# A change to a kernel

A Trainium2 kernel in raw Bass. Each change is traced through the code before it is run; then its result is given, and at the end why.

## The inputs

From the reference program:

~~~python
D_MODEL = 1024
BATCH = 1
SEQ = 512
DEPTH = 1
DEC_BATCH = 8
DEC_SEQ = 8
PAST_LEN = 4096
PAGE_SIZE = 128
PLE_DIM = 256
MIX_WIDTH = D_MODEL
MLSTM_WIDTH = MIX_WIDTH // 2
MLSTM_HEADS = 4
MLSTM_DH = MLSTM_WIDTH // MLSTM_HEADS
MLSTM_CHUNK = 64
POOL_WIDTH = MIX_WIDTH - MLSTM_WIDTH
POOL_WINDOWS = (2, 4, 8, 16)
POOL_GROUPS = len(POOL_WINDOWS)
POOL_GDIM = POOL_WIDTH // POOL_GROUPS
POOL_BUF = max(POOL_WINDOWS) - 1
IN_COLS = 4 * MLSTM_WIDTH + 2 * MLSTM_HEADS + POOL_WIDTH
N_EXPERTS = 64
TOP_K = 8
N_EXPERT_GROUPS = 8
TOPK_GROUPS = 4
EXPERT_FF = 256
SHARED_FF = 256
ROUTED_SCALE = 2.5
MOE_BLOCK = 1024
NORM_EPS = 1e-6
kernel_name = "hymba_mlstm_pool_moe_ple_step"
~~~

The reference program's inputs, by name, type and shape:

~~~text
x_prompt: float32 [1, 512, 1024]
x_sample: float32 [8, 8, 1024]
p_prompt: float32 [1, 1, 512, 256]
p_sample: float32 [1, 8, 8, 256]
state_C: float32 [1, 8, 4, 128, 128]
state_n: float32 [1, 8, 4, 128]
state_m: float32 [1, 8, 4]
state_pool: float32 [1, 8, 15, 512]
norm_mix_g: float32 [1, 1024]
w_in: float32 [1, 1024, 2568]
b_igate: float32 [1, 4]
b_fgate: float32 [1, 4]
head_norm_g: float32 [1, 512]
w_pool: float32 [1, 4, 128, 128]
pool_scale: float32 [1, 512]
w_out: float32 [1, 1024, 1024]
norm_ffn_g: float32 [1, 1024]
router_w: float32 [1, 1024, 64]
router_bias: float32 [1, 64]
ex_w1: float32 [1, 64, 1024, 256]
ex_w3: float32 [1, 64, 1024, 256]
ex_w2: float32 [1, 64, 256, 1024]
sh_w1: float32 [1, 1024, 256]
sh_w3: float32 [1, 1024, 256]
sh_w2: float32 [1, 256, 1024]
norm_ple_g: float32 [1, 1024]
w_ple_gate: float32 [1, 1024, 1024]
w_ple_proj: float32 [1, 256, 1024]
final_norm_g: float32 [1024]
~~~

## The kernel

This version passes the check below. Parts that the changes do not touch are left out, as marked.

~~~python
from contextlib import ExitStack
import concourse.bass as bass
from concourse import mybir
F32 = mybir.dt.float32
I32 = mybir.dt.int32
BF16 = mybir.dt.bfloat16
ALU = mybir.AluOpType
ACT = mybir.ActivationFunctionType
AX = mybir.AxisListType
P = 128
EPS = 1e-6
NEG = -1e30
# ... lines 13 to 15 left out
def psum_groups(NT, H, KH):
# ... lines 17 to 29 left out
    for h in range(H):
        g += [(("S", h, j), "v") for j in range(4)]
# ... lines 32 to 52 left out
    g += [(("shT", 1), "s"), (("ord",), "v"), (("sh", 2), "s"), (("pk", 0), "v"), (("shT", 4), "s")]
    g += [(("pT", i), "s") for i in range(NT)]
    g += [(("pk", 1), "v"), (("sh", 3), "s"), (("shT", 2), "s"), (("pk", 2), "v"), (("shT", 3), "s")]
# ... lines 56 to 65 left out
def tail_order(NT):
    return [NT - 1] + list(range(NT - 1))
def expert_steps(kinds):
    steps, p = [], 0
    for kind in kinds:
        if kind == "S":
            steps.append(("S", (p,), 0))
            p += 1
        elif kind == "Q":
            steps.append(("Q", (p, p + 1), 0))
# ... lines 76 to 80 left out
def decoder_step(nc, x_prompt, x_sample, p_prompt, p_sample, state_C, state_n, state_m, state_pool,
# ... lines 82 to 86 left out
    _, SEQ, DM = x_prompt.shape
    NB, DS, _ = x_sample.shape
    H = state_C.shape[2]
    NE = ex_w1.shape[1]
# ... lines 91 to 93 left out
    NP_ = SEQ // P
    NT = NP_ + 1
# ... lines 96 to 99 left out
    KT = DM // P
# ... lines 101 to 111 left out
    HALF = expert_steps("SPPPQPPPSQQ")
    HS = len(HALF)
    HP = NE // 2
    STEPS = 2 * HS
    DEPTH = 6
# ... lines 117 to 120 left out
    for n, (_, places, _) in enumerate(HALF):
        for p in places:
            ENDS[p] = n
    REFILL = {n: [] for n in range(HS)}
    holds = {HOMES[p]: p for p in range(5)}
    for p in range(5, HP + 5):
        was = holds[HOMES[p % HP]]
        REFILL[ENDS[was]].append(p)
        holds[HOMES[p % HP]] = p if p < HP else p - HP
    assert sorted(ENDS) == list(range(HP)) and sum(map(len, REFILL.values())) == HP
# ... lines 131 to 136 stand in the diff
    BLK = [0]
    for j in range(NP_):
        BLK.append(BLK[-1] + SEQ - P * j)
    ctx = ExitStack()
    with ctx:
        def sb(name, shape, dt=F32):
            return ctx.enter_context(nc.sbuf_tensor(name, shape, dt))
        def sem(name):
            return ctx.enter_context(nc.semaphore(name))
# ... lines 146 to 163 left out
        before = sb("before", [P, P], BF16)
        onesb = sb("onesb", [P, P], BF16)
        onesf = sb("onesf", [P, P])
        iotaf = sb("iotaf", [P, P])
        iotaq = sb("iotaq", [P, 4])
        iotam, iotar = sb("iotam", [P, 3]), sb("iotar", [P, 2])
# ... lines 170 to 191 left out
        def carve(phase, n, at=None):
            if at is None:
                at = used[phase]
                used[phase] += n
                assert used[phase] <= ARENA
            return arena[:, at:at + n], at
        def mx(n):
            return carve("mixer", n)[0]
        def ex(n):
            return carve("experts", n)[0]
        def over(at, n):
            return carve("mixer", n, at)[0]
# ... lines 204 to 232 left out
        a_row, M_row, m_row = (mx(T)[0:H, :] for _ in range(3))
# ... lines 234 to 260 left out
        homes = [ex(WORDS + 2 * DM) for _ in range(2)]
# ... lines 262 to 266 left out
        NC = 5 * NT
        xgT_raw, xgT_at = carve("experts", 2 * DM)
        xgT = [xgT_raw[:, DM * k:DM * k + DM].rearrange("p (c t) -> p c t", t=P) for k in range(2)]
        np_w = ex(NE)[0:1, :]
        ex(2 * K * DM - TE * NC - used["experts"])
        table = ex(TE * NC).rearrange("p (e c) -> p e c", c=NC)
        tmod = table[:, :, 0:NT]
        tquo = table[:, :, NT:2 * NT]
        tpick = table[:, :, 2 * NT:NC].bitcast(BF16).rearrange("p e (i c) -> p e i c", c=6)
        xg = [ex(DM) for _ in range(2)]
        lower = ex(NG * NG).rearrange("p (a b) -> p a b", b=NG)
        top = ex(NT * K).rearrange("p (i k) -> p i k", k=K)
        ids, key_col, rank_col = (ex(1)[0:NE, :] for _ in range(3))
        revs = ex(NE)[0:NE, :]
        sh_at = anat_at - 2 * KT * FF
        assert used["experts"] <= sh_at and sh_at >= nb_at + H * DE
        og = [arena[:, sh_at + DM * k:sh_at + DM * k + DM] for k in range(2)]
        sw13 = arena[:, sh_at:anat_at].rearrange("p (w c f) -> p w c f", w=2, f=FF)
        ex(anat_at - used["experts"])
        hs = ex(FF)
        hh = ex(FF)
        hu = ex(FF)
        hT = ex(2 * P).rearrange("p (c t) -> p c t", t=P)
        cols = [ex(NC) for _ in range(2)]
        match32 = [ex(NT * P // 2).bitcast(BF16).rearrange("p (i q j) -> p i q j", q=4, j=32) for _ in range(2)]
        inq = [ex(NT * 4).rearrange("p (i a) -> p i a", a=4) for _ in range(2)]
        valq = [ex(NT * 4 * 6 // 2).bitcast(BF16).rearrange("p (i a c) -> p i a c", a=4, c=6) for _ in range(2)]
        picked = ex(4 * 6).rearrange("p (a c) -> p a c", c=6)
# ... lines 295 to 303 stand in the diff
        selb = ex(NT * NE // 2).bitcast(BF16).rearrange("p (i e) -> p i e", e=NE)
        sc_, bi_, t1_ = (g_a[:, NT * NE * k:NT * NE * (k + 1)].rearrange("p (i e) -> p i e", e=NE) for k in range(3))
        rbias = g_a[:, 3 * NT * NE:3 * NT * NE + NE]
        sw2 = arena[:, sh_at + 2 * DM:sh_at + 4 * DM].rearrange("p (c n) -> p c n", n=DM)
        ptile = mixpj[:, 0:NT * PLE].rearrange("p (i n) -> p i n", n=PLE)
# ... lines 309 to 313 left out
        assert sel_at + 3 * NT * NE + 8 * NT * NG <= 2 * DM and KT * (T + NE) <= NT * DM
        assert xgT_at + sel_at >= v_at and xgT_at + 2 * DM <= nb_at and NT * PLE <= WORDS
# ... lines 316 to 327 left out
        place32 = [c[:, 0:NT] for c in cols]
        placeq = [c[:, NT:2 * NT] for c in cols]
        pick6 = [c[:, 2 * NT:NC].bitcast(BF16).rearrange("p (i c) -> p i c", i=NT) for c in cols]
# ... lines 331 to 339 left out
        yrow = [sb(f"yrow{k}", [P, 1], I32) for k in range(DEPTH)]
        outrow = [sb(f"outrow{k}", [P, 1], I32) for k in range(2)]
# ... lines 342 to 344 left out
        bank = [ctx.enter_context(nc.psum_tensor(f"bank{k}", [P, 512], F32)) for k in range(8)]
# ... lines 346 to 353 left out
        filled = sem("filled")
# ... lines 355 to 368 left out
        s_sh, s_sh2, s_p, s_rt = sem("s_sh"), sem("s_sh2"), sem("s_p"), sem("s_rt")
# ... lines 370 to 379 left out
        s_colx, s_inqx = sem("s_colx"), sem("s_inqx")
        s_gather = [sem("s_gather0"), sem("s_gather1")]
        s_scatter = [sem("s_scatter0"), sem("s_scatter1")]
        (s_cols, s_inq, s_onehot, s_index, s_picked, s_gate, s_h, s_xgT, s_out1, s_silu, s_hT, s_out0,
         s_psel, s_mm1, s_pht, s_mm2) = (sem(n) for n in (
             "s_cols", "s_inq", "s_onehot", "s_index", "s_picked", "s_gate", "s_h", "s_xgT", "s_out1", "s_silu",
             "s_hT", "s_out0", "s_psel", "s_mm1", "s_pht", "s_mm2"))
# ... lines 387 to 394 left out
        AT = {key: n for n, (key, _) in enumerate(GROUPS)}
# ... lines 396 to 399 left out
        def free_bank(pe, *key):
# ... lines 401 to 404 left out
            return bank[g % 8]
        def full_bank(eng, *key):
            eng.wait_ge(filled, AT[key] + 1)
            return bank[AT[key] % 8]
# ... lines 409 to 414 left out
        def drain(e, ins, *key):
            progress[e] += 1
            assert ORD[key] == (e, progress[e]), (key, ORD[key], progress[e])
            ins.then_inc(drained[e], 1)
# ... lines 419 to 422 left out
        def chunk(name):
            return ring[:, CH.index(name) % 2, :]
        def chunk_in(eng, name):
            c = CH.index(name)
            eng.wait_ge(s_ring[c % 2], 16 * (c // 2 + 1))
        def kind(j):
            return HALF[j % HS][0]
        def shares(j):
            return kind(j) != "S"
        def places(j):
# ... lines 433 to 438 stand in the diff
            return HOMES[p % HP]
        def loads_before(p):
# ... lines 441 to 453 stand in the diff
        @block.sync
        def _(sp):
            xin = [x_prompt[0, P * i:P * i + P, :] for i in range(NP_)] + [x_sample.rearrange("b t d -> (b t) d")]
            sp.dma_start(x[:, 0, :], xin[0]).then_inc(s_x[0], 16)
            sp.dma_start(g1_row[:, :], norm_mix_g[0].rearrange("(c p) -> c p", p=P)).then_inc(s_ga, 16)
# ... lines 459 to 464 left out
            def load_chunk(name):
                c = CH.index(name)
# ... lines 467 to 549 left out
            def load13(k, e):
                for w, src in enumerate((ex_w1, ex_w3)):
                    sp.dma_start(w13[k][:, w],
                                 src[0, bass.ds(e, 1)].rearrange("a (p c) f -> p (a c) f", c=KT)).then_inc(s_w13[k], 16)
            def load2(k, e):
                sp.dma_start(w2s[k], ex_w2[0, bass.ds(e, 1)].rearrange("a (p c) n -> p (a c) n", c=2)
                             ).then_inc(s_w2[k], 16)
            def expert(m):
                return sp.value_load(order[0:1, bass.ds(m, 1)], min_val=0, max_val=NE - 1)
# ... lines 559 to 576 left out
            e, f = expert(3), expert(4)
# ... lines 578 to 583 left out
            sp.dma_start(sw2, sh_w2[0].rearrange("(c p) n -> p c n", p=P)).then_inc(s_sh2, 16)
            sp.wait_ge(s_np, 1)
            passes = sp.value_load(np_i[0:1, 0:1], min_val=1, max_val=PASSES)
            def half_pass(done, place, stop):
                e = {}
                for n in range(HS + 1):
                    now = [p for p in REFILL[n] if p < stop] if n < HS else []
                    then = [p for p in REFILL[n - 1] if p < stop] if n else []
                    for p in now:
                        e[p] = expert(place(p))
                    if now:
                        sp.wait_ge(s_mm1, done + (n + 1))
                    for p in now:
                        load13(HOMES[p % HP], e[p])
                    if then:
                        sp.wait_ge(s_mm2, done + n)
                    for p in then:
                        load2(HOMES[p % HP], e[p])
# ... lines 602 to 612 stand in the diff
            sp.wait_ge(s_mm2, more * STEPS + (max(final[0], final[1]) + 1))
            load_chunk("gt0")
            sp.wait_ge(s_mm2, more * STEPS + STEPS)
            sp.dma_start(g_b[:, :], bc(final_norm_g)).then_inc(s_gb, 16)
            for b in range(2):
                sp.wait_ge(s_scatter[b], passes * (STEPS // 2 * 16) + 16)
# ... lines 619 to 634 left out
            for n in range(2):
                half = slice(512 * n, 512 * n + 512)
                sp.wait_ge(s_y, NT + n)
                sp.dma_start(yout[TAIL[-1]][:, half], x[:, TAIL[-1], half]).then_inc(s_yo[0], 16)
# ... lines 639 to 641 left out
        def _(pool):
# ... lines 643 to 710 left out
            pool.tensor_copy(iotaf[:, :], iotai)
            for c in range(4):
                pool.memset(iotaq[:, c:c + 1], float(c))
            for c in range(3):
                pool.memset(iotam[:, c:c + 1], float(c))
            for c in range(2):
                pool.memset(iotar[:, c:c + 1], float(c))
# ... lines 718 to 733 left out
            for b in range(2):
                pool.dma_start(y_dram[K * T + b:K * T + b + 1, 0:P], onesf[0:1, :]).then_inc(s_scatter[b], 16)
            for g in range(H):
# ... lines 737 to 741 left out
                at = 0
                for k in range(g + 1):
                    w = 1 << k
                    dst = wsum[:, k % 2, :]
                    at += w
                    ins = pool.tensor_tensor(dst[:, at:EXT], src[:, at:EXT], src[:, at - w:EXT - w], ALU.add)
# ... lines 748 to 762 left out
            pool.tensor_tensor(Ds, Ds, bd.unsqueeze(1).to_broadcast([NS, H, NS]), ALU.mult).then_inc(s_msks, 1)
            def root(n, r, i0, i1):
                pool.wait_ge(s_var, n + 1)
                nh = neg_half[0:r, :].unsqueeze(2).to_broadcast([r, i1 - i0, H])
# ... lines 767 to 793 left out
            for what, ps, _ in HALF:
                if what != "P":
                    for p in ps:
                        pool.memset(np_w[:, p:NE:HP], 4.0 / LANES[what])
            pool.tensor_copy(tpick[:, :, :, 0], partf[:, :].unsqueeze(1).to_broadcast([P, TE, NT]))
            pool.tensor_copy(tpick[:, :, :, 1], tilef[:, :].unsqueeze(1).to_broadcast([P, TE, NT]))
            pool.memset(xg[0], 0.0)
            link(pool.memset(xg[1], 0.0))
            RANKS = {"S": FIXED - 1, "P": FIXED + 1, "Q": NE - HP // 16 * 6}
            in_half = {"S": 2, "P": 24, "Q": 6}
            count = {"S": 0, "P": 0, "Q": 0}
            ranks = rank_i.rearrange("p (h q) -> p h q", h=2)
            for what, ps, n in HALF:
                if n == 0:
                    run = 4 if what == "P" else len(ps)
                    at = min(ps)
                    ins = pool.iota(ranks[:, :, at:at + run], pattern=[[in_half[what], 2], [1, run]],
                                    base=RANKS[what] + count[what], channel_multiplier=0)
                    count[what] += run
            assert count == in_half
# ... lines 814 to 818 left out
            pool.tensor_copy(rank_row, rank_i)
# ... lines 820 to 837 left out
            def gather(at, j):
                b, k = j % 2, depth(j)
                pool.wait_ge(s_index, at)
                wait_on_its_own()
                for a in range(4):
                    pool.indirect_dma_start(xg[b][:, 256 * a:256 * a + 256], None, xs_quarter,
                                            bass.IndirectOffsetOnAxis(slot[k][:, a:a + 1], 0),
# ... lines 845 to 850 left out
            with pool.Fori(0, passes, 1) as r:
                def scatter(base, j):
                    b = (j + 1) % 2
                    pool.wait_ge(s_out0, base + j)
                    pool.wait_ge(s_out1, base + j)
                    wait_on_its_own()
                    pool.indirect_dma_start(y_dram, bass.IndirectOffsetOnAxis(outrow[b][:, 0:1], 0),
                                            og[b], None, bounds_check=K * T - 1, oob_is_err=False
                                            ).then_inc(s_scatter[b], 16)
                def step(base, j, first=False):
                    pool.wait_ge(s_xgT, base + (j + 1))
                    gather(base + (j + 3), j + 2)
                    if not first:
                        scatter(base, j)
                for j in range(STEPS):
                    step(r * STEPS, j, j == 0)
                scatter(r * STEPS, STEPS)
            pool.wait_ge(s_xgT, passes * STEPS + 2)
# ... lines 869 to 881 left out
        def _(act):
# ... lines 883 to 1020 left out
            with act.Fori(0, passes, 1) as r:
                def out(base, half, j):
                    b = (j + 1) % 2
                    act.wait_ge(s_mm2, base + j)
                    act.wait_ge(s_scatter[b], half + (j + 1) // 2 * 16)
                    act.copy(og[b][:, 0:512], bank[5][:, :]).then_inc(s_out0, 1)
                def step(base, half, j, first=False):
                    act.wait_ge(s_mm1, base + (j + 1))
                    act.activation(hs, bank[2][:, 0:FF], ACT.Silu).then_inc(s_silu, 1)
                    if not first:
                        out(base, half, j)
                    act.wait_ge(s_pht, base + (j + 1))
                    act.copy(hT, bank[4][:, 0:2 * P].rearrange("p (c t) -> p c t", t=P)).then_inc(s_hT, 1)
                for j in range(STEPS):
                    step(r * STEPS, r * (STEPS * 8), j, j == 0)
                out(r * STEPS, r * (STEPS * 8), STEPS)
# ... lines 1037 to 1045 left out
            def gates(a, n):
# ... lines 1047 to 1053 left out
                half = rstd[0:r, i:i + 1]
                if i == NP_:
                    act.activation(dst[:, 0:512], b[0:r, :], ACT.Tanh, scale=half)
                    ins = act.activation(dst[:, 512:DM], b[r:2 * r, :], ACT.Tanh, scale=half)
                else:
                    ins = act.activation(dst[:, 512 * n:512 * n + 512], b[0:r, :], ACT.Tanh, scale=half)
# ... lines 1060 to 1068 left out
            def final_square_half(n, acc):
                i = TAIL[NT - 1]
                half = slice(512 * n, 512 * n + 512)
                act.wait_ge(s_x3, NT + n)
                act.activation(junk[:, half], x[:, i, half], ACT.Square, accum_out=acc[:, i:i + 1]).then_inc(s_sqf, 1)
# ... lines 1074 to 1096 left out
        def _(dve):
# ... lines 1098 to 1123 left out
            for i in range(NT):
                r = ROWS[i]
                for n in range(2):
                    b = full_bank(dve, "x1T", i, n)
                    drain("v", dve.tensor_tensor(
                        xT[:, 4 * n:4 * n + 4, tok(i)], b[:, :].rearrange("p (c t) -> p c t", t=P)[:, :, 0:r],
                        g1[:, 4 * n:4 * n + 4].unsqueeze(2).to_broadcast([P, 4, r]), ALU.mult), "x1T", i, n)
# ... lines 1131 to 1155 left out
            m0b = m0row.unsqueeze(2).to_broadcast([H, NB, DS])
# ... lines 1157 to 1232 left out
            for h in range(H):
# ... lines 1234 to 1242 left out
                for j in range(NP_):
                    b = full_bank(dve, "S", h, j)
                    dve.wait_ge(s_msk, NP_ * h + j + 1)
                    drain("v", dve.tensor_tensor(PT[:, BLK[j]:BLK[j + 1]], b[:, 0:SEQ - P * j],
                                                 D[:, BLK[j]:BLK[j + 1]], ALU.mult), "S", h, j)
                wait_drained(dve, "S", h, NP_ - 1)
# ... lines 1249 to 1263 left out
            def weighted_k(h):
# ... lines 1265 to 1267 left out
                drain("v", dve.tensor_tensor(kw[:, h % 2], b[:, :].rearrange("p (j d) -> p j d", d=P),
                                             wcol[:, :, h:h + 1].to_broadcast([P, NP_, P]), ALU.mult), "kn", h)
            def state_v(h):
                if h:
                    after(dve, "C", h - 1, 2)
                dve.tensor_tensor(Vb[0:NS], v[0:NS, NP_, h, :].unsqueeze(1).to_broadcast([NS, NB, DE]),
                                  Ds[:, h, DS - 1:NS:DS].unsqueeze(2).to_broadcast([NS, NB, DE]), ALU.mult
# ... lines 1275 to 1284 left out
            def head_out(i):
# ... lines 1286 to 1290 left out
                link(dve.tensor_tensor(hb.rearrange("p (h d) -> p h d", d=P), (nb[:, i] if i < NP_ else nbs)[:, :, 0:P],
                                       fac[0:r, 5, i, :].unsqueeze(2).to_broadcast([r, H, P]), ALU.mult))
                dve.scalar_tensor_tensor(out=hb, in0=so[0:r, i, :], scalar=1.0, in1=hb, op0=ALU.add, op1=ALU.mult
                                         ).then_inc(s_ha, 1)
            def turn_ha(i):
                b = full_bank(dve, "haT", i)
                r = ROWS[i]
                drain("v", dve.tensor_tensor(
                    mixT[:, 0:H, tok(i)], b[:, :].rearrange("p (h t) -> p h t", t=P)[:, :, 0:r],
                    hn_g.unsqueeze(2).to_broadcast([P, H, r]), ALU.mult), "haT", i)
# ... lines 1301 to 1323 left out
            for k in range(2):
# ... lines 1325 to 1327 left out
                dve.tensor_tensor(Ds[:, hh2, :], ms[0:NS, :, 0:NS],
                                  anat[0:NS, 0, NP_, hh2].unsqueeze(2).to_broadcast([NS, 2, NS]), ALU.subtract)
# ... lines 1330 to 1396 left out
            def choose_groups(q):
                def spread(t):
                    return flat(t).unsqueeze(2).to_broadcast([P, q.n * NG, NG])
# ... lines 1400 to 1403 left out
                link(dve.tensor_tensor(q.bi, q.sc, rbias.unsqueeze(1).to_broadcast([P, q.n, NE]), ALU.add))
                link(dve.tensor_reduce(flat(q.g[0]), by_group(q.bi), AX.X, ALU.max))
                link(dve.tensor_tensor(by_group(q.t1), by_group(q.bi), spread(q.g[0]), ALU.is_equal))
# ... lines 1407 to 1414 left out
                for i in range(q.n):
                    s = q.g[3][:, i, :]
                    row_a = s.unsqueeze(2).to_broadcast([P, NG, NG])
                    row_b = s.unsqueeze(1).to_broadcast([P, NG, NG])
                    dve.tensor_tensor(q.t1[:, i, :].rearrange("p (a b) -> p a b", b=NG), row_b, row_a, ALU.is_gt)
                    dve.tensor_tensor(q.t2[:, i, :].rearrange("p (a b) -> p a b", b=NG), row_b, row_a, ALU.is_equal)
                link(dve.memset(small[0:1, 30:31], 0.0))
                low = lower.rearrange("p a b -> p (a b)").unsqueeze(1).to_broadcast([P, q.n, NE])
# ... lines 1423 to 1442 left out
            def weigh(q):
                link(dve.tensor_reduce(q.g[7][:, :, 0], q.gt, AX.X, ALU.add))
                link(dve.reciprocal(q.g[7][:, :, 1], q.g[7][:, :, 0]))
                link(dve.tensor_tensor(q.gt, q.gt, q.g[7][:, :, 1:2].to_broadcast([P, q.n, NE]), ALU.mult))
# ... lines 1447 to 1470 left out
            link(dve.scalar_tensor_tensor(out=keys, in0=count, scalar=float(NE), in1=revs, op0=ALU.mult, op1=ALU.add))
            link(dve.tensor_tensor(hits, keys, ident[0:NE, 0:NE], ALU.mult))
            link(dve.tensor_reduce(key_col, hits, AX.X, ALU.add))
            link(dve.tensor_scalar(hits, keys, key_col, None, ALU.is_gt))
            link(dve.tensor_reduce(rank_col, hits, AX.X, ALU.add))
            dve.tensor_scalar(hits, rank_row, rank_col, None, ALU.is_equal).then_inc(s_order, 1)
# ... lines 1477 to 1485 left out
            link(dve.tensor_copy(tmod[:, 0:NE, :].rearrange("p e i -> p i e"), quo_i))
            b = full_bank(dve, "ord")
            dve.tensor_scalar(order[0:1, 0:NE], b[0:1, 0:NE], 0.25, None, ALU.add).then_inc(s_order, 1)
            drain("v", dve.tensor_scalar(np_k[:, :], b[0:1, NE:2 * NE], 0.25, None, ALU.add), "ord")
# ... lines 1490 to 1504 stand in the diff
                dve.tensor_tensor(match32[b].rearrange("p i q j -> p i (q j)"),
# ... lines 1506 to 1537 stand in the diff
                dve.wait_ge(s_token, at)
                dve.tensor_scalar(slot[k][:, :], token[k % 2][:, :], 0.5, quarter[:, 0:1], ALU.mult, ALU.add
                                  ).then_inc(s_index, 1)
                dve.wait_ge(s_picked, at)
                dve.tensor_reduce(rowf[k % 2][:, :], picked[:, :, 0:3], AX.XY, ALU.add).then_inc(s_gate, 1)
                done(dve.tensor_reduce(gate[k][:, :], picked[:, :, 3:6], AX.XY, ALU.add))
# ... lines 1544 to 1563 stand in the diff
            link(dve.tensor_reduce(np_f[0:1, 3:4], np_c[:, :], AX.X, ALU.max))
            link(dve.tensor_tensor(np_f[0:1, 0:1], np_f[0:1, 0:1], np_f[0:1, 3:4], ALU.max))
            link(dve.tensor_scalar(np_f[0:1, 1:2], np_f[0:1, 0:1], -0.5, 1.0 / P, ALU.add, ALU.mult))
            link(dve.tensor_scalar(np_c[:, 0:PASSES - 1], iotaf[0:1, 1:PASSES], np_f[0:1, 1:2], None, ALU.is_lt))
            link(dve.tensor_reduce(np_f[0:1, 2:3], np_c[:, 0:PASSES - 1], AX.X, ALU.add))
            dve.tensor_copy(np_i[0:1, 1:2], np_f[0:1, 2:3])
            dve.tensor_scalar(np_i[0:1, 0:1], np_f[0:1, 2:3], 1.0, None, ALU.add).then_inc(s_np, 1)
# ... lines 1571 to 1579 stand in the diff
                row = table[:, bass.ds(heads[k], 1), :]
                dve.tensor_copy(table[:, NE + k:NE + k + 1, 0:NT], row[:, :, 0:NT])
                dve.tensor_scalar(table[:, NE + k:NE + k + 1, NT:2 * NT], row[:, :, NT:2 * NT],
                                  (-4.0, -3.0, -3.0, -3.0, -3.0, -3.0)[k], None, ALU.add)
                dve.tensor_copy(table[:, NE + k:NE + k + 1, 2 * NT:NC], row[:, :, 2 * NT:NC])
# ... lines 1585 to 1595 stand in the diff
                    b = bank[Y_BANKS[n % 3]]
                    if n == 0:
                        parts = [(x[0:NS, NP_, 0:512], b[0:NS, :]), (x[0:NS, NP_, 512:DM], b[NS:2 * NS, :])]
                    else:
                        c = 512 * ((n - 1) % 2)
                        parts = [(x[:, (n - 1) // 2, c:c + 512], b[:, :])]
                    for into, y in parts:
                        ins = dve.scalar_tensor_tensor(out=into, in0=y, scalar=in_first[0:y.shape[0], :], in1=into,
                                                       op0=ALU.mult, op1=ALU.add)
                    ins.then_inc(s_yd, 1)
                def step(base, half, rows, mixed, ys, j, first=False):
                    dve.wait_ge(s_silu, base + (j + 1))
# ... lines 1608 to 1627 stand in the diff
                dve.tensor_scalar(iotar[:, :], iotar[:, :], 2.0, None, ALU.add).then_inc(s_place, 1)
                dve.wait_ge(s_yd, r * NY + NY)
                dve.memset(in_first, 0.0).then_inc(s_place, 1)
                dve.wait_ge(s_place, r * 4 + 4)
            dve.wait_ge(s_gather[0], passes * (STEPS * 32) + 64)
            dve.wait_ge(s_gather[1], passes * (STEPS * 32) + 64)
            dve.wait_ge(s_xgT, passes * STEPS + 2)
# ... lines 1635 to 1652 left out
            def x3t(a):
# ... lines 1654 to 1656 left out
                drain("v", dve.tensor_tensor(
                    xT[:, 0:4, tok(i)], b[:, :].rearrange("p (c t) -> p c t", t=P)[:, :, 0:r],
                    g3[:, 0:4].unsqueeze(2).to_broadcast([P, 4, r]), ALU.mult), "x3T", i, 0)
# ... lines 1660 to 1668 left out
            def embed_half(n):
                i = TAIL[NT - 1]
                half = slice(512 * n, 512 * n + 512)
                wait_drained(dve, "gt", i, n)
                g = gsig[(NT - 1) % 2][:, half]
                link(dve.scalar_tensor_tensor(out=g, in0=g, scalar=1.0, in1=proj[:, i, half], op0=ALU.add,
                                              op1=ALU.mult))
                dve.scalar_tensor_tensor(out=x[:, i, half], in0=g, scalar=0.5, in1=x[:, i, half], op0=ALU.mult,
                                         op1=ALU.add).then_inc(s_x3, 1)
            def final_half(n):
                i = TAIL[NT - 1]
                half = slice(512 * n, 512 * n + 512)
                dve.scalar_tensor_tensor(out=x[:, i, half], in0=x[:, i, half], scalar=rstdf[:, i:i + 1],
                                         in1=g_b[:, half], op0=ALU.mult, op1=ALU.mult).then_inc(s_y, 1)
# ... lines 1683 to 1709 left out
        def _(pe):
# ... lines 1711 to 1803 left out
            for h in range(H):
                for j in range(NP_):
                    b = free_bank(pe, "S", h, j)
# ... lines 1807 to 1811 left out
                wait_drained(pe, "S", h, NP_ - 1)
                for i in range(NP_):
                    b = free_bank(pe, "num", h, i)
                    for j in range(i + 1):
                        at = BLK[j] + P * (i - j)
                        ins = pe.matmul(b[:, 0:DE], PT[:, at:at + P], v[:, j, h, :], start=(j == 0), stop=(j == i))
# ... lines 1818 to 1873 left out
            def first(i, c0=0, c1=KT):
# ... lines 1875 to 1884 left out
            def turn_h(i):
                r = ROWS[i]
                pe.wait_ge(s_hsh, SHARED_ORDER.index(i) + 1)
# ... lines 1888 to 1958 left out
            first(0, 0, 3)
            router(3)
            first(0, 3, 5)
            turn_x(4)
            first(0, 5, KT)
            router(4)
            first(1)
            turn_h(0)
            first(NP_)
# ... lines 1968 to 1976 left out
            turn_h(1)
            first(2, 0, 4)
            pe.wait_ge(s_order, 1)
            b = free_bank(pe, "ord")
# ... lines 1981 to 2009 stand in the diff
            for i in range(NT):
                r = ROWS[i]
                b = free_bank(pe, "pT", i)
                for c in range(2):
                    ins = pe.transpose(b[:, P * c:P * c + r], ptile[0:r, i, P * c:P * c + P], ident[0:r, 0:r])
                ins.then_inc(filled, 1)
            first(3, 0, 2)
            first_pick(1)
            first(3, 2, KT)
# ... lines 2019 to 2023 left out
            for key, _ in GROUPS[AT["shT", 3] - 7:AT["shT", 3] + 1]:
                wait_drained(pe, *key)
            with pe.Fori(0, passes, 1) as r:
                def lanes(j):
                    n = P * LANES[kind(j)] // 4
                    return (slice(0, n), slice(n, P)) if shares(j) else (slice(0, P),)
                def in_lanes(b, j, lhs, rhs, start, stop):
                    if kind(j) != "P":
                        for t, p in zip(lanes(j), places(j)):
                            ins = pe.matmul(b[t, :], lhs[:, t], rhs(home(p)), start=start, stop=stop)
                        return ins
                    own, common = places(j)
                    for lane in range(4):
                        t = slice(LANE * lane, LANE * lane + LANE)
                        ins = pe.matmul(b[t, :], lhs[:, t], rhs(home(own if lane < 3 else common)), start=start,
                                        stop=stop)
                    return ins
                def mm2(base, r, j):
                    pe.wait_ge(s_hT, base + (j + 1))
                    for p in places(j):
                        pe.wait_ge(s_w2[home(p)], r * (LOADS[home(p)] * 32) + (loads_before(p) * 16 + 16))
                    for half in range(2):
                        n = slice(512 * half, 512 * half + 512)
                        for c in range(2):
                            ins = in_lanes(bank[5 + half], j, hT[:, c], lambda k: w2s[k][:, c, n], c == 0, c == 1)
                    ins.then_inc(s_mm2, 1)
# ... lines 2050 to 2055 stand in the diff
                        two_lanes(b, lambda c: h[:, c], lambda c: sw2[:, c, 0:512], lambda c: sw2[:, c, 512:DM], 512, 2
                                  ).then_inc(s_yf, 1)
                        return
                    h, at = hTs[(n - 1) // 2], 512 * ((n - 1) % 2)
# ... lines 2060 to 2065 stand in the diff
                    for c in range(KT):
                        wc = 2 * (c % 4) + c // 4
# ... lines 2068 to 2081 stand in the diff
                    for c in range(2):
                        ins = pe.transpose(bank[4][:, P * c:P * c + P], hh[:, c:FF:2], ident[:, :])
                    ins.then_inc(s_pht, 1)
                for j in range(STEPS):
                    step(r * STEPS, r, j)
                pe.wait_ge(s_out1, r * STEPS + (STEPS - 1))
                mm2(r * STEPS, r, STEPS - 1)
# ... lines 2089 to 2102 left out
            def leave_loop(k):
                if k == 5:
                    pe.wait_ge(s_out0, passes * STEPS)
                if k == 6:
                    pe.wait_ge(s_out1, passes * STEPS)
                if k == 7:
                    pe.wait_ge(s_gate, passes * STEPS + 3)
# ... lines 2110 to 2118 left out
            def gate_part(i, n, c0, c1):
                r = ROWS[i]
                w = chunk(f"gt{n}").rearrange("p (c n) -> p c n", n=512)
                for c in range(c0, c1):
                    ins = pe.matmul(bank[AT["gt", i, n] % 8][0:r, :], xT[:, c, tok(i)], w[:, c, :], start=(c == 0),
# ... lines 2124 to 2137 left out
            pe.wait_ge(s_yd, passes * NY)
# ... lines 2139 to 2170 left out
def kernel(**inputs):
# ... lines 2172 to 2177 left out
    for name in _INS:
        a = _np.ascontiguousarray(inputs[name])
        arrays[f"in_{name}"] = a
        args.append(nc.dram_tensor(f"in_{name}", a.shape, _mybir.dt.from_np(a.dtype), kind="ExternalInput").ap())
    depth, batch = inputs["p_prompt"].shape[:2]
    heads, dh = inputs["state_n"].shape[2:]
# ... lines 2184 to 2186 left out
    for b in (batch, nb):
        shapes += [(depth, b, heads, dh, dh), (depth, b, heads, dh), (depth, b, heads), (depth, b, rows, width)]
    for name, shape in zip(_OUTS, shapes):
        args.append(nc.dram_tensor(f"out_{name}", shape, _mybir.dt.float32, kind="ExternalOutput").ap())
# ... lines 2191 to 2193 left out
~~~

## The check

Each version is built for the chip and then run in the instruction-level simulator with its race detector on. The run must end, and the outputs must be finite and agree with the reference within bounds. A version can fail by a data race, a semaphore race, a deadlock, NaN or inf, wrong values, a read of memory that it has not written, or a refusal by the build. The simulator fills memory that was never written with NaN and refuses most reads of bytes that still belong to an earlier tile.

## Change 1, to the kernel above

~~~diff
--- before.py
+++ after.py
@@ -131,6 +131,8 @@
     LANES = {"S": 4, "P": 3, "Q": 2}
     SHARED_ORDER = [0, 1, NP_, 2, 3]
     NY = 2 * NP_ + 1
+    SECOND = {10: (0, 1, 2), 21: (3,), 22: (4, 5), 33: (6, 7, 8)}
+    assert [n for j in sorted(SECOND) for n in SECOND[j]] == list(range(NY))
     TE = NE + 7
     assert (SEQ, NS, DM, H, NE, FF, PLE, R) == (512, 64, 1024, 4, 64, 256, 256, 15)
     STORES = 1 + 1 + NB + 2 + 1 + NB + 2
@@ -295,9 +297,11 @@
         colsx = ex(NC)
         matchx_raw = ex(NT * P // 2)
         matchx = matchx_raw.bitcast(BF16).rearrange("p (i q j) -> p i q j", q=4, j=32)
-        inqx = ex(NT * 2).rearrange("p (i a) -> p i a", a=2)
-        valqx = ex(NT * 2 * 6 // 2).bitcast(BF16).rearrange("p (i a c) -> p i a c", a=2, c=6)
-        rank_row, keys, hits = (ex(NE)[0:NE, :] for _ in range(3))
+        rank_row, keys = (ex(NE)[0:NE, :] for _ in range(2))
+        hits_raw = ex(NE)
+        hits = hits_raw[0:NE, :]
+        inqx = hits_raw[:, 0:NT * 3].rearrange("p (i a) -> p i a", a=3)
+        valqx = hits_raw[:, NT * 3:NT * 3 + NT * 3 * 6 // 2].bitcast(BF16).rearrange("p (i a c) -> p i a c", a=3, c=6)
         np_k, np_c = keys[0:1, :].bitcast(I32), rank_row[0:1, :]
         rank_i, rev_i = (matchx_raw[0:NE, NE * k:NE * k + NE].bitcast(I32) for k in range(2))
         id_i = matchx_raw[0:NE, 2 * NE:2 * NE + 1].bitcast(I32)
@@ -433,6 +437,8 @@
             return [HP * (j // HS) + p for p in HALF[j % HS][1]]
         def turn_of(j):
             return HALF[j % HS][2]
+        def joins(j):
+            return kind(j) == "Q" or (kind(j) == "P" and turn_of(j) == 0)
         def depth(j):
             return j % STEPS % DEPTH
         def home(p):
@@ -441,13 +447,9 @@
             q = p % HP
             return p // HP * LOADS[home(p)] + HOMES[0:q].count(home(p))
         Y_BANKS = (0, 1, 3)
-        def second_groups(j):
-            if j > NP_:
-                return []
-            return [2 * j - 1, 2 * j] if j else [0]
         SHARED = [0]
         for j in range(2 * STEPS):
-            SHARED.append(SHARED[-1] + shares(j))
+            SHARED.append(SHARED[-1] + joins(j))
         def bc(dram_row, n=P):
             return dram_row.partition_broadcast(n)
         block = ctx.enter_context(nc.Block())
@@ -602,11 +604,11 @@
             with sp.Fori(0, passes * 2 - 1) as h:
                 half_pass(h * HS, lambda p: sp.snap((h * HP + p) % NE), HP + 5)
             more = sp.value_load(np_i[0:1, 1:2], min_val=0, max_val=PASSES - 1)
-            sp.wait_ge(s_mm1, more * STEPS + HS)
+            half_pass(more * STEPS + HS, lambda p: HP + p, HP)
+            sp.wait_ge(s_mm1, more * STEPS + (max(SECOND) + 1))
             for n in range(2):
                 sp.dma_start(w_pj[:, :, n], w_ple_proj[0, :, 512 * n:512 * n + 512].rearrange("(c p) n -> p c n", p=P)
                              ).then_inc(s_pj, 16)
-            half_pass(more * STEPS + HS, lambda p: HP + p, HP)
             final = {HOMES[p]: ENDS[p] + HS for p in range(HP)}
             sp.wait_ge(s_mm1, more * STEPS + (final[0] + 1))
             load_chunk("gt1")
@@ -1490,15 +1492,9 @@
             dve.wait_ge(s_split, 2)
             def expert(m):
                 return dve.value_load(order[0:1, bass.ds(m, 1)], min_val=0, max_val=NE + AHEAD - 1)
-            def one_hot_shared(at, n, b, e0, e1, j):
-                w = LANES[kind(j)]
-                wx = 4 - w
-                lanes = iotam[:, :] if w == 3 else iotar[:, :]
-                lanes_x = iotam[:, turn_of(j):turn_of(j) + 1] if w == 3 else iotar[:, :]
-                dve.tensor_copy(cols[b], table[:, bass.ds(e0, 1), :].rearrange("p a c -> p (a c)")
+            def one_hot(at, b, e, w, lanes):
+                dve.tensor_copy(cols[b], table[:, bass.ds(e, 1), :].rearrange("p a c -> p (a c)")
                                 ).then_inc(s_cols, 1)
-                dve.tensor_copy(colsx, table[:, bass.ds(e1, 1), :].rearrange("p a c -> p (a c)")
-                                ).then_inc(s_colx, 1)
                 dve.wait_ge(s_cols, at)
                 dve.tensor_tensor(inq[b][:, :, 0:w], placeq[b].unsqueeze(2).to_broadcast([P, NT, w]),
                                   lanes.unsqueeze(1).to_broadcast([P, NT, w]), ALU.is_equal).then_inc(s_inq, 1)
@@ -1506,32 +1502,29 @@
                                   place32[b].unsqueeze(2).to_broadcast([P, NT, P]),
                                   iotaf[:, :].unsqueeze(1).to_broadcast([P, NT, P]), ALU.is_equal)
                 dve.wait_ge(s_inq, at)
-                dve.tensor_tensor(valq[b][:, :, 0:w], inq[b][:, :, 0:w].unsqueeze(3).to_broadcast([P, NT, w, 6]),
-                                  pick6[b].unsqueeze(2).to_broadcast([P, NT, w, 6]), ALU.mult)
+                return dve.tensor_tensor(valq[b][:, :, 0:w], inq[b][:, :, 0:w].unsqueeze(3).to_broadcast([P, NT, w, 6]),
+                                         pick6[b].unsqueeze(2).to_broadcast([P, NT, w, 6]), ALU.mult)
+            def one_hot_common(n, e, w, lanes):
+                dve.tensor_copy(colsx, table[:, bass.ds(e, 1), :].rearrange("p a c -> p (a c)")
+                                ).then_inc(s_colx, 1)
                 dve.wait_ge(s_colx, n)
-                dve.tensor_tensor(inqx[:, :, 0:wx], colsx[:, NT:2 * NT].unsqueeze(2).to_broadcast([P, NT, wx]),
-                                  lanes_x.unsqueeze(1).to_broadcast([P, NT, wx]), ALU.is_equal).then_inc(s_inqx, 1)
+                dve.tensor_tensor(inqx[:, :, 0:w], colsx[:, NT:2 * NT].unsqueeze(2).to_broadcast([P, NT, w]),
+                                  lanes.unsqueeze(1).to_broadcast([P, NT, w]), ALU.is_equal).then_inc(s_inqx, 1)
                 dve.tensor_tensor(matchx.rearrange("p i q j -> p i (q j)"),
                                   colsx[:, 0:NT].unsqueeze(2).to_broadcast([P, NT, P]),
                                   iotaf[:, :].unsqueeze(1).to_broadcast([P, NT, P]), ALU.is_equal)
                 dve.wait_ge(s_inqx, n)
-                dve.tensor_tensor(valqx[:, :, 0:wx], inqx[:, :, 0:wx].unsqueeze(3).to_broadcast([P, NT, wx, 6]),
+                dve.tensor_tensor(valqx[:, :, 0:w], inqx[:, :, 0:w].unsqueeze(3).to_broadcast([P, NT, w, 6]),
                                   colsx[:, 2 * NT:NC].bitcast(BF16).rearrange("p (i c) -> p i c", i=NT).unsqueeze(2)
-                                  .to_broadcast([P, NT, wx, 6]), ALU.mult).then_inc(s_onehot, 1)
-            def one_hot(at, b, e):
-                dve.tensor_copy(cols[b], table[:, bass.ds(e, 1), :].rearrange("p a c -> p (a c)")
-                                ).then_inc(s_cols, 1)
-                dve.wait_ge(s_cols, at)
-                dve.tensor_tensor(inq[b], placeq[b].unsqueeze(2).to_broadcast([P, NT, 4]),
-                                  iotaq[:, :].unsqueeze(1).to_broadcast([P, NT, 4]), ALU.is_equal).then_inc(s_inq, 1)
-                dve.tensor_tensor(match32[b].rearrange("p i q j -> p i (q j)"),
-                                  place32[b].unsqueeze(2).to_broadcast([P, NT, P]),
-                                  iotaf[:, :].unsqueeze(1).to_broadcast([P, NT, P]), ALU.is_equal)
-                dve.wait_ge(s_inq, at)
-                dve.tensor_tensor(valq[b], inq[b].unsqueeze(3).to_broadcast([P, NT, 4, 6]),
-                                  pick6[b].unsqueeze(2).to_broadcast([P, NT, 4, 6]), ALU.mult).then_inc(s_onehot, 1)
-            def index(at, k, b, done):
-                got = b[:, 0:24].rearrange("p (a c) -> p a c", c=6)
+                                  .to_broadcast([P, NT, w, 6]), ALU.mult)
+            def one_hots(base, mixed, j, own, common):
+                if joins(j):
+                    w, lanes = (3, iotam[:, :]) if kind(j) == "P" else (2, iotar[:, :])
+                    one_hot_common(mixed + SHARED[j + 1], common, w, lanes)
+                w, lanes = {"S": (4, iotaq[:, :]), "P": (3, iotam[:, :]), "Q": (2, iotar[:, :])}[kind(j)]
+                one_hot(base + (j + 1), j % 2, own, w, lanes).then_inc(s_onehot, 1)
+            def index(at, k, b, t, done):
+                got = b[:, 6 * t:6 * t + 24].rearrange("p (a c) -> p a c", c=6)
                 dve.tensor_reduce(token[k % 2][:, :], got[:, :, 0:2], AX.X, ALU.add).then_inc(s_token, 1)
                 dve.tensor_tensor(picked, got, diagq[:, :].unsqueeze(2).to_broadcast([P, 4, 6]), ALU.mult
                                   ).then_inc(s_picked, 1)
@@ -1544,20 +1537,20 @@
                 dve.wait_ge(s_gate, at)
                 dve.tensor_scalar(yrow[k][:, :], rowf[k % 2][:, :], 8.0 * FAR, None, ALU.add)
             def first_index(j):
-                index(j + 1, j, full_bank(dve, "pk", j), lambda ins: drain("v", ins, "pk", j))
+                index(j + 1, j, full_bank(dve, "pk", j), turn_of(j), lambda ins: drain("v", ins, "pk", j))
             def turned_rows(at, b):
                 dve.wait_ge(s_gather[b], at)
                 dve.transpose(xgT[b][:, :, :].rearrange("p c (a t) -> p a c t", t=32),
                               xg[b].rearrange("p (a c t) -> p a c t", c=KT, t=32)).then_inc(s_xgT, 1)
             heads = [NE - 1 - k for k in range(FIXED)]
-            one_hot(1, 0, heads[0])
+            one_hots(0, 0, 0, heads[0], None)
             first_index(0)
-            one_hot_shared(2, SHARED[2], 1, heads[1], heads[2], 1)
+            one_hots(0, 0, 1, heads[1], heads[2])
             wait_drained(dve, "ord")
             dve.wait_ge(s_order, 2)
             heads += [expert(k) for k in range(FIXED, AHEAD - 1)]
             first_index(1)
-            one_hot_shared(3, SHARED[3], 0, heads[3], heads[2], 2)
+            one_hots(0, 0, 2, heads[3], None)
             link(dve.tensor_scalar(np_k[:, :], np_k[:, :], 6, 1023, ALU.arith_shift_right, ALU.bitwise_and))
             link(dve.tensor_copy(np_c[:, :], np_k[:, :]))
             link(dve.tensor_tensor(np_c[:, :], np_c[:, :], np_w[:, :], ALU.mult))
@@ -1571,9 +1564,9 @@
             dve.wait_ge(s_silu_sh, NT)
             after(dve, "shT", 2)
             dve.tensor_tensor(hh, hu, hs, ALU.mult).then_inc(s_hsh, 1)
+            first_index(2)
             turned_rows(64, 0)
-            first_index(2)
-            one_hot_shared(4, SHARED[4], 1, heads[4], heads[2], 3)
+            one_hots(0, 0, 3, heads[4], None)
             turned_rows(64, 1)
             heads += [expert(AHEAD - 1)]
             for k in range(AHEAD):
@@ -1585,11 +1578,13 @@
             dve.wait_ge(s_np, 1)
             passes = dve.value_load(np_i[0:1, 0:1], min_val=1, max_val=PASSES)
             with dve.Fori(0, passes, 1) as r:
-                def out(base, half, j):
+                def out_rows(half, j):
+                    b = (j + 1) % 2
+                    dve.wait_ge(s_scatter[b], half + (j + 1) // 2 * 16)
+                    dve.tensor_copy(outrow[b][:, :], yrow[depth(j - 1)][:, :])
+                def out(base, j):
                     b = (j + 1) % 2
                     dve.wait_ge(s_mm2, base + j)
-                    dve.wait_ge(s_scatter[b], half + (j + 1) // 2 * 16)
-                    dve.tensor_copy(outrow[b][:, :], yrow[depth(j - 1)][:, :])
                     dve.tensor_copy(og[b][:, 512:DM], bank[6][:, :]).then_inc(s_out1, 1)
                 def add_second(ys, n):
                     dve.wait_ge(s_yf, ys + (n + 1))
@@ -1608,20 +1603,20 @@
                     dve.scalar_tensor_tensor(out=hh, in0=bank[2][:, FF:2 * FF], scalar=gate[depth(j)][:, 0:1],
                                              in1=hs, op0=ALU.mult, op1=ALU.mult).then_inc(s_h, 1)
                     if not first:
-                        out(base, half, j)
-                    for n in second_groups(j):
+                        out_rows(half, j)
+                    dve.wait_ge(s_psel, base + (j + 1))
+                    index(base + (j + 4), depth(j + 3), bank[7], turn_of(j + 3), lambda ins: None)
+                    own, common = (places(j + 4) + [None])[0:2]
+                    one_hots(base, mixed, j + 4, expert(own), expert(common) if joins(j + 4) else None)
+                    if not first:
+                        out(base, j)
+                    for n in SECOND.get(j, ()):
                         add_second(ys, n)
-                    dve.wait_ge(s_psel, base + (j + 1))
-                    index(base + (j + 4), depth(j + 3), bank[7], lambda ins: None)
                     turned_rows(rows + (j // 2 + 2) * 64, j % 2)
-                    e = [expert(p) for p in places(j + 4)]
-                    if shares(j + 4):
-                        one_hot_shared(base + (j + 5), mixed + SHARED[j + 5], j % 2, e[0], e[1], j + 4)
-                    else:
-                        one_hot(base + (j + 5), j % 2, e[0])
                 for j in range(STEPS):
                     step(r * STEPS, r * (STEPS * 8), r * (STEPS * 32), r * SHARED[STEPS], r * NY, j, j == 0)
-                out(r * STEPS, r * (STEPS * 8), STEPS)
+                out_rows(r * (STEPS * 8), STEPS)
+                out(r * STEPS, STEPS)
                 dve.wait_ge(s_onehot, r * STEPS + (STEPS + 4))
                 dve.tensor_scalar(iotaq[:, :], iotaq[:, :], 4.0, None, ALU.add).then_inc(s_place, 1)
                 dve.tensor_scalar(iotam[:, :], iotam[:, :], 3.0, None, ALU.add).then_inc(s_place, 1)
@@ -1981,29 +1976,23 @@
             pe.matmul(b[0:1, 0:NE], ids, hits, start=True, stop=True)
             pe.matmul(b[0:1, NE:2 * NE], key_col, hits, start=True, stop=True).then_inc(filled, 1)
             first(2, 4, KT)
-            def pick(at, b, out):
+            def pick(at, b, out, j, common):
+                t, w = turn_of(j), LANES[kind(j)]
                 pe.wait_ge(s_onehot, at)
                 for i in range(NT):
-                    ins = pe.matmul(out[:, 0:24], match32[b][:, i].rearrange("p q j -> p (q j)"),
-                                    valq[b][:, i].rearrange("p a c -> p (a c)"), start=(i == 0), stop=(i == NT - 1))
-                return ins
-            def pick_shared(at, b, out, j):
-                w = LANES[kind(j)]
-                pe.wait_ge(s_onehot, at)
-                for i in range(NT):
-                    pe.matmul(out[:, 0:6 * w], match32[b][:, i].rearrange("p q j -> p (q j)"),
-                              valq[b][:, i, 0:w].rearrange("p a c -> p (a c)"), start=(i == 0), stop=(i == NT - 1))
-                for i in range(NT):
-                    ins = pe.matmul(out[:, 6 * w:24], matchx[:, i].rearrange("p q j -> p (q j)"),
-                                    valqx[:, i, 0:4 - w].rearrange("p a c -> p (a c)"), start=(i == 0),
+                    ins = pe.matmul(out[:, 6 * t:6 * t + 6 * w], match32[b][:, i].rearrange("p q j -> p (q j)"),
+                                    valq[b][:, i, 0:w].rearrange("p a c -> p (a c)"), start=(i == 0),
                                     stop=(i == NT - 1))
+                if common:
+                    wx = 3 if kind(j) == "P" else 2
+                    for i in range(NT):
+                        ins = pe.matmul(out[:, 6 * (w + t):6 * (w + wx)], matchx[:, i].rearrange("p q j -> p (q j)"),
+                                        valqx[:, i, t:wx].rearrange("p a c -> p (a c)"), start=(i == 0),
+                                        stop=(i == NT - 1))
                 return ins
             def first_pick(j):
                 b = free_bank(pe, "pk", j)
-                if shares(j):
-                    pick_shared(j + 1, j % 2, b, j).then_inc(filled, 1)
-                else:
-                    pick(j + 1, j % 2, b).then_inc(filled, 1)
+                pick(j + 1, j % 2, b, j, j > 0).then_inc(filled, 1)
             first_pick(0)
             turn_h(NP_)
             pe.wait_ge(s_p, 16 * NT)
@@ -2050,6 +2039,8 @@
                 def second(ys, n):
                     if n >= 3:
                         pe.wait_ge(s_yd, ys + (n - 2))
+                    else:
+                        pe.wait_ge(s_sh2, 16)
                     b = bank[Y_BANKS[n % 3]]
                     if n == 0:
                         h = hTs[NP_]
@@ -2060,6 +2051,8 @@
                     reduce_over(b[:, :], lambda c: h[:, c], lambda c: sw2[:, c, at:at + 512], 2).then_inc(s_yf, 1)
                 def step(base, r, j):
                     b = j % 2
+                    for n in SECOND.get(j, ()):
+                        second(r * NY, n)
                     for p in places(j):
                         pe.wait_ge(s_w13[home(p)], r * (LOADS[home(p)] * 64) + (loads_before(p) * 32 + 32))
                     pe.wait_ge(s_xgT, base + (j + 1))
@@ -2068,14 +2061,9 @@
                         ins = in_lanes(bank[2], j, xgT[b][:, c], lambda k: w13[k][:, :, wc, :], c == 0, c == KT - 1)
                     ins.then_inc(s_mm1, 1)
                     pe.wait_ge(s_gate, base + (j + 3))
-                    if shares(j + 3):
-                        pick_shared(base + (j + 4), (j + 3) % 2, bank[7], j + 3).then_inc(s_psel, 1)
-                    else:
-                        pick(base + (j + 4), (j + 3) % 2, bank[7]).then_inc(s_psel, 1)
-                    if j == 0:
-                        pe.wait_ge(s_sh2, 16)
-                    for n in second_groups(j):
-                        second(r * NY, n)
+                    pick(base + (j + 4), (j + 3) % 2, bank[7], j + 3, joins(j + 3) or j == 0).then_inc(s_psel, 1)
+                    if j > 1:
+                        pe.wait_ge(s_out1, base + (j - 1))
                     if j:
                         mm2(base, r, j - 1)
                     pe.wait_ge(s_h, base + (j + 1))
~~~

### Trace

1. Hunks in order.
 - `SECOND` spreads nine shared second-matmul groups over steps 10, 21, 22, 33.
 - `inqx`/`valqx` grow to three lanes and move onto `hits_raw`.
 - `joins(j)` is new; `SHARED` counts joins; `second_groups` goes.
 - SP: the `w_pj` load moves behind the last `half_pass` and waits on `s_mm1`.
 - DVE: `one_hot`, `one_hot_common`, `one_hots`; `index` reads at column `6 * t`.
 - DVE prologue: `first_index(2)` now precedes `turned_rows(64, 0)`.
 - DVE loop: `out` splits into `out_rows` and `out`; psel/index/one_hots move ahead of `out`.
 - PE: one `pick` with column offsets in bank 7; `second` at step start; new wait on `s_out1`.

2. Step table. `in_half` gives 24 P places for six P letters, 4 each. The turns (lanes_x index 0 to 2) and the prologue heads (1,2), (3,2), (4,2) give three steps per P with a common expert. Q gives one step for two places. So HS = 2 + 18 + 3 = 23 and STEPS = 46. In a half: 0 S, 1-9 P, 10 Q, 11-19 P, 20 S, 21-22 Q. Do SECOND's keys exist? 10, 21, 22, 33 are all below 46, and all are Q steps. The groups are 3+1+2+3 = 9 = NY.

3. `pick` columns. P turn 0: own 0:18, common 6*3=18 to 36 from `valqx[:, i, 0:3]`. `got` 0:24 = own lanes plus common lane 0. Turn 1: own 6:24, no common; `got` 6:30 takes 24:30, common lane 1, left from turn 0. Turn 2: own 12:30, `got` 12:36 takes 30:36, common lane 2. Own of turn 1 does not reach 24; own of turn 2 ends at 30. Does `start=(i == 0)` of turn 1 destroy 24:36? The Trainium skill (PSUM) says only bits are cleared; unwritten bytes keep their data and stay readable by VectorE. Nothing accumulates onto those columns later. No other loop matmul targets bank 7. Values hold.

4. Where the bank is not carried over. `first_pick(1)`: turn 0, common. `first_pick(2)`: turn 1 with `j > 0`, common at 24:36 from lanes 1:3, in its own bank. Loop j=0 picks step 3, turn 2: `or j == 0` writes 30:36 from lane 2 into bank 7. `got` 12:36 is fully written. Q: own 0:12, common 12:24, wx=2. S: 0:24. Across passes, j=43, 44, 45 pick 46 (S), 47 (join), 48 (turn 1); the next j=0 rewrites lane 2 from `matchx`. Closed.

5. Is `matchx` still step 1's at that j=0? The last common one-hot is step 47 at j=43; 48 and 49 do not join. Step 4's common is built at j=0 after `dve.wait_ge(s_psel, base + 1)`, so after the pick. In general common j+4 follows psel j+1, which covers pick j+3. Lanes: 47 is built before `iotam` gains 3, from table rows shifted by -3 as before, giving lanes 0..2 of the next pass. Correct.

6. Visibility. `s_onehot` is raised by the `valq` multiply, after the common writes on the same strict-FIFO DVE queue. RAW inside the common part goes through `s_colx` and `s_inqx`. Counts: SHARED[2]=1, SHARED[5]=2, SHARED[46]=18, so step 47 in pass 0 waits for 19 and the next pass's step 4 waits 18+2=20. They match the increments. `s_cols` goes 1, 2, 3, 4, then base+5.

7. `hits` alias. 15 words + 45 words = 60 of 64; the bf16 start is 60 bytes into it, aligned. PE reads `hits` in the "ord" matmuls. `one_hots(0, 0, 1, ...)` writes it before `wait_drained(dve, "ord")`: a race? DVE has already run `b = full_bank(dve, "ord")`, which waits for the second matmul's `filled`, and matmuls complete in order. Closed. `np_k` and `np_c` lie in `keys` and `rank_row`, not `hits`. The carve shrinks by 40 words; the omitted overlay lines cannot be checked.

8. Prologue order. `first_index(2)` needs pick 2, which needs `s_onehot` 3, issued earlier. PE has no `s_xgT` wait before the loop in printed lines. `turned_rows` has no drain, so the drain order stands. `one_hots` 3 writes `match32[1]` after `first_index(1)`. No cycle.

9. DVE loop, bank 6. Formerly `out` came before `index`, so `s_gate` protected bank 6. Now mm2(j-1) at PE step j must follow out(j-1): `pe.wait_ge(s_out1, base + (j - 1))` for j > 1. At j=2 it needs base+1, raised by out(1). At j=1 of a later pass, is the previous out(46) ordered? PE waits `s_gate` base+4, raised by DVE step 0 after that out. The tail keeps its wait for STEPS-1. Bank 5: ACT's out(j-1) precedes its hT(j-1), which mm2(j-1) awaits.

10. `yrow` wrap. depth(j+3) at j=43 is 46 → 0, and depth(42) = 0, a collision. `out_rows` copies `yrow[depth(j-1)]` before `index` overwrites it; j=44 (1,1) and j=45 (2,2) likewise. `out_rows(46)` reads depth 3, not written until the next pass. `outrow` is rewritten only after its `s_scatter[b]` wait: pass stride 23*16 = 368 = 46*8.

11. Deadlock in a middle trip, j=12. DVE: silu 12, s_h, scatter for out(10), then psel 13. PE: mm1(12), `s_gate` base+15 from DVE step 11, onehot base+16 from step 11, psel, `s_out1` base+11 from step 11, mm2(11). DVE then finishes out(12) after mm2(11). Pool's scatter 10 needs gather 12, whose index came at DVE step 9. No back edge.

12. Second groups. PE j=10: n=0,1,2 into banks 0,1,3 after `s_sh2`. j=21: n=3 needs s_yd 1. j=22: n=4,5 need 2,3. j=33: n=6,7,8 need 4,5,6; six adds are done by step 22. Adds total 9 before the end-of-pass wait. Next pass n=0 follows step 33's adds through later `s_gate` values. The loops printed write neither `sw2` nor the shared hT tiles (`og` is below sh_at+2*DM), and they already had to survive earlier passes.

13. SP. If `w_pj` overlays operands of the second groups, it must wait for step 33 of the last pass: `more * STEPS + 34`. second(33) precedes mm1(33) on PE, so the count covers the reads. "gt1" waits on final[0]+1, with final at least 43. The moved `half_pass` does not depend on `w_pj`.

14. Weighing. No fault found. Riskiest are the kept common columns 24:36 of bank 7, closed by bit-only clearing, and bank 6 reuse, closed by the new `s_out1` wait. The residual doubt is the unseen overlay layout shifted by 40 words. The forecast is a pass.

Verdict before the run: it passes the check (chance of passing: 87 in 100).

### Result

The version passed the check. It also gave the right result on a Trainium2 chip.

## Why change 1 passed

A near version failed with a data race:

~~~text
PsumBankConflict: PSUM bank conflict (core 0): PE WRITE(bank6) and the earlier DVE READ(bank6) both use PSUM bank 6, partitions 0-31, and nothing orders them: the earlier instruction is DVE instruction #464 and engine PE is only synchronized with DVE instructions through #462.
Prior Instruction I-4983 : DVE TensorCopy out=[dt.float32@arena_set+19170:[[25450, 128], [1, 512]]] in=[dt.float32@bank6_set:[[512, 128], [1, 512]]]  update:S[s_out1]++1
[cut]
~~~

From that version to this one (the hunks that bear on the fault; one other is left out):

~~~diff
--- before.py
+++ after.py
@@ -1579,9 +1579,11 @@
             passes = dve.value_load(np_i[0:1, 0:1], min_val=1, max_val=PASSES)
             with dve.Fori(0, passes, 1) as r:
-                def out(base, half, j):
+                def out_rows(half, j):
+                    b = (j + 1) % 2
+                    dve.wait_ge(s_scatter[b], half + (j + 1) // 2 * 16)
+                    dve.tensor_copy(outrow[b][:, :], yrow[depth(j - 1)][:, :])
+                def out(base, j):
                     b = (j + 1) % 2
                     dve.wait_ge(s_mm2, base + j)
-                    dve.wait_ge(s_scatter[b], half + (j + 1) // 2 * 16)
-                    dve.tensor_copy(outrow[b][:, :], yrow[depth(j - 1)][:, :])
                     dve.tensor_copy(og[b][:, 512:DM], bank[6][:, :]).then_inc(s_out1, 1)
                 def add_second(ys, n):
@@ -1601,4 +1603,6 @@
                     dve.scalar_tensor_tensor(out=hh, in0=bank[2][:, FF:2 * FF], scalar=gate[depth(j)][:, 0:1],
                                              in1=hs, op0=ALU.mult, op1=ALU.mult).then_inc(s_h, 1)
+                    if not first:
+                        out_rows(half, j)
                     dve.wait_ge(s_psel, base + (j + 1))
                     index(base + (j + 4), depth(j + 3), bank[7], turn_of(j + 3), lambda ins: None)
@@ -1606,5 +1610,5 @@
                     one_hots(base, mixed, j + 4, expert(own), expert(common) if joins(j + 4) else None)
                     if not first:
-                        out(base, half, j)
+                        out(base, j)
                     for n in SECOND.get(j, ()):
                         add_second(ys, n)
@@ -2058,4 +2063,6 @@
                     pe.wait_ge(s_gate, base + (j + 3))
                     pick(base + (j + 4), (j + 3) % 2, bank[7], j + 3, joins(j + 3) or j == 0).then_inc(s_psel, 1)
+                    if j > 1:
+                        pe.wait_ge(s_out1, base + (j - 1))
                     if j:
                         mm2(base, r, j - 1)
~~~

The easiest place to break is the reuse of bank 6. The change makes DVE run `index` and `one_hots` before `out`. PE's wait `pe.wait_ge(s_gate, base + (j + 3))` is met by the index of DVE step j-1, which now comes before that step's read of bank 6. So `s_gate` no longer covers `out(j-1)` when PE issues `mm2(base, r, j - 1)`. The near version has this gap. Its message names a PE write to bank6 and an earlier DVE read, I-4983, a TensorCopy with update `s_out1`. That is the copy in `out`.

This version adds `if j > 1: pe.wait_ge(s_out1, base + (j - 1))`, the count that `out(j-1)` raises. At j = 1, `s_gate` base+4 comes from DVE step 0, after the previous pass's last `out`. The deciding rule is the message's: nothing may leave two engines' accesses to one bank and partitions unordered. The Trainium skill on PSUM likewise asks for a semaphore guard by bank and quadrant.

`out_rows` also moved ahead of `index`. At j = 43, `depth(46)` and `depth(42)` are both 0, so a late copy of `yrow` would take the next pass's row. That value fault is from the code, not run by itself.

The trace in hindsight. The forecast was right. Step 9 decided it: it saw that `s_gate` stopped covering bank 6 and that the new `s_out1` wait restores the order, with the tail and the pass boundary counted. Step 10 found the `yrow` wrap at j = 43, 44 and 45, and its numbers recount. Recounted as well: 23 and 46 steps, 18 joins, 60 of 64 words, 40 words saved, the scatter stride 368. Step 7 left the overlays shifted by 40 words open; the passing run, and the right result on the chip, settle that doubt. In step 13, "with final at least 43" rests on `HOMES`, whose definition is left out, and its reason for the `w_pj` wait is put conditionally for the same kind of reason.

To carry over. When a consumer's PSUM read is moved behind the instruction whose semaphore used to release the bank, check that the next writer's waits still cover the read, for example by waiting on the read's own increment or on that of a later compute instruction of the same engine (as `s_gate` at j = 1), also at the first step and across passes, and check rotating slots where the index wraps at the pass end.
